# A change to a kernel

A Trainium2 kernel in Tile for eight cores. Each change is traced through the code before it is run; then its result is given, and at the end why.

## The inputs

From the reference program:

~~~python
D_MODEL = 1024
BATCH = 1
SEQ = 1024
DEPTH = 1
CHUNK = 64
D_MIX = D_MODEL
GDN_HEADS = 4
GDN_HEAD_DIM = 128
GDN_WIDTH = GDN_HEADS * GDN_HEAD_DIM
SC_WIDTH = D_MIX - GDN_WIDTH
SC_GROUPS = 8
GDN_CONV = 4
SC_CONV = 3
D_FF = -(-8 * D_MODEL // (3 * 256)) * 256
RMS_EPS = 1e-6
L2_EPS = 1e-6
Q_OFF = 0
K_OFF = GDN_WIDTH
V_OFF = 2 * GDN_WIDTH
Z_OFF = 3 * GDN_WIDTH
A_OFF = 4 * GDN_WIDTH
BETA_OFF = A_OFF + GDN_HEADS
SCB_OFF = BETA_OFF + GDN_HEADS
SCC_OFF = SCB_OFF + SC_WIDTH
SCH_OFF = SCC_OFF + SC_WIDTH
D_IN = SCH_OFF + SC_WIDTH
kernel_name = "hybrid_gdn_shortconv_adaln_block"
_drawn_inputs = setup_float32
def setup_float32(seed: int = 0) -> dict:
    key = jax.random.key(0)
    ks = jax.random.split(key, 20)
    f32 = jnp.float32
    nrm = lambda k, shape, scale: jax.random.normal(k, shape, f32) * scale
    dt = jnp.exp(jax.random.uniform(ks[8], (DEPTH, GDN_HEADS), f32, math.log(1e-3), math.log(1e-1)))
    return {
        "x": nrm(ks[0], (BATCH, SEQ, D_MODEL), 1.0),
        "c": nrm(ks[1], (BATCH, D_MODEL), 1.0),
        "w_ada": nrm(ks[2], (DEPTH, D_MODEL, 6 * D_MODEL), 0.5 * D_MODEL ** -0.5),
        "b_ada": nrm(ks[3], (DEPTH, 6 * D_MODEL), 0.02),
        "norm1_w": 1.0 + nrm(ks[4], (DEPTH, D_MODEL), 0.02),
        "w_in": nrm(ks[5], (DEPTH, D_MODEL, D_IN), D_MODEL ** -0.5),
        "conv_qkv_w": nrm(ks[6], (DEPTH, GDN_CONV, 3 * GDN_WIDTH), GDN_CONV ** -0.5),
        "A_log": jnp.log(jax.random.uniform(ks[7], (DEPTH, GDN_HEADS), f32, 1.0, 16.0)),
        "dt_bias": dt + jnp.log(-jnp.expm1(-dt)),
        "gdn_norm_w": 1.0 + nrm(ks[9], (DEPTH, GDN_HEAD_DIM), 0.02),
        "conv_short_w": nrm(ks[10], (DEPTH, SC_CONV, SC_WIDTH), SC_CONV ** -0.5),
        "w_out": nrm(ks[11], (DEPTH, D_MIX, D_MODEL), D_MIX ** -0.5),
        "norm2_w": 1.0 + nrm(ks[12], (DEPTH, D_MODEL), 0.02),
        "w_gate": nrm(ks[13], (DEPTH, D_MODEL, D_FF), D_MODEL ** -0.5),
        "w_up": nrm(ks[14], (DEPTH, D_MODEL, D_FF), D_MODEL ** -0.5),
        "w_down": nrm(ks[15], (DEPTH, D_FF, D_MODEL), D_FF ** -0.5),
        "norm_f_w": 1.0 + nrm(ks[16], (D_MODEL,), 0.02),
    }
def setup_float32(seed=0):
    import zlib
    import numpy as np
    out = dict(_drawn_inputs(seed))
    spreads = {}
    factors = {'norm1_w': 5.691, 'gdn_norm_w': 64.0, 'norm2_w': 53.549, 'norm_f_w': 8.744}
    for name, (base, spread) in spreads.items():
        noise = np.random.default_rng([zlib.crc32(name.encode()), seed]).standard_normal(out[name].shape)
        drawn = base * np.exp(spread * noise) if base else spread * noise
        out[name] = __import__('jax').numpy.asarray(drawn.astype(out[name].dtype))
    for name, factor in factors.items():
        out[name] = (out[name] * factor).astype(out[name].dtype)
    return out
def setup_inputs():
    return {k: jnp.asarray(v).astype(jnp.bfloat16) for k, v in setup_float32(0).items()}
~~~

## The kernel

This version passes the check below. Parts that the changes do not touch are left out, as marked.

~~~python
import numpy as np
import ml_dtypes
import concourse.bass as bass
from concourse import mybir
ACT = mybir.ActivationFunctionType
ALU = mybir.AluOpType
AX = mybir.AxisListType
BF = mybir.dt.bfloat16
F32 = mybir.dt.float32
P = 128
LEVELS = (1, 2, 4, 8, 16, 32, 64)
def input_shard_spec():
    eight = ("core_a", "core_b", "hbm")
    return {"w_ada": (None, eight, None), "c": (None, eight)}
def _constants():
    i = np.arange(P)
    r, c = i[:, None], i[None, :]
    upper = (r <= c).astype(np.float32)
    mats = [
        (r == c).astype(np.float32),
        upper,
        -upper,
# ... lines 23 to 29 left out
def kernel(tc, ins, outs):
    E_ = mybir.EngineType
    with tc.manual_schedule(engines={E_.PE, E_.Activation, E_.DVE, E_.Pool}):
        _body(tc, ins, outs)
def _body(tc, ins, outs):
    nc = tc.nc
    V, S, G, T = nc.vector, nc.scalar, nc.gpsimd, nc.tensor
    groups = [list(range(8))]
    with tc.sbuf_pool(name="sb", bufs=1) as sb, tc.sbuf_pool(name="wst", bufs=1) as wst, \
            tc.psum_pool(name="ps", bufs=1) as pp:
        def ps(shape, dt=F32):
            return pp.tile(shape, dt, name="g", tag="g", bufs=4)
        def bank(tag, shape, dt=F32):
            return pp.tile(shape, dt, name=tag, tag=tag, bufs=1)
        bulk = []
        def load(out, in_, after=None, depth=3):
            d = nc.sync.dma_start(out=out, in_=in_)
            for prev in ([bulk[-depth]] if len(bulk) >= depth else []) + ([after] if after is not None else []):
                tc.add_manual_dep(
                    d.ins, prev.ins.name,
                    mybir.DependencyInfo(mybir.DependencyClass.Sync, mybir.DependencyReason.DATA),
                    reason="bounded DMA queue",
                )
            bulk.append(d)
            return d
        S.preload_act_table_set("natural_log_exp_and_others")
        const_np = _constants()
        ncm = const_np.shape[1]
        cdram = nc.inline_tensor(const_np, name="cmats")
        cm = sb.tile([P, ncm], BF, name="cm")
        wa = wst.tile([P, 2048], BF, name="wa")
        nc.sync.dma_start(out=wa[:], in_=ins["w_ada"][0, :, 0:2048])
        ccol = sb.tile([P, 1], BF, name="ccol")
        S.dma_start(out=ccol[:], in_=ins["c"][0, :].rearrange("(p o) -> p o", o=1))
        S.dma_start(out=cm[:, 0:P], in_=cdram[:, 0:P])
        pid = nc.sync.partition_id()
        xt = sb.tile([P, 1024], BF, name="xt")
        nc.sync.dma_start(out=xt[:], in_=ins["x"][0, bass.ds(pid * P, P), :])
        xh = sb.tile([4, 1024], BF, name="xh")
        nc.sync.dma_start(out=xh[:], in_=ins["x"][0, bass.ds(((pid + 7) & 7) * P + 124, 4), :])
        par = sb.tile([P, P], BF, name="par")
        V.memset(par[:], 0.0)
        row = lambda ap: ap.rearrange("(r f) -> r f", f=P)
        S.dma_start(out=par[0:48, :], in_=row(ins["b_ada"][0]))
        S.dma_start(out=par[48:56, :], in_=row(ins["norm1_w"][0]))
        S.dma_start(out=par[64:112, :], in_=row(ins["conv_qkv_w"][0].rearrange("j n -> (j n)")))
        G.dma_start(out=par[56:64, :], in_=row(ins["norm2_w"][0]))
        G.dma_start(out=par[112:124, :], in_=row(ins["conv_short_w"][0].rearrange("j n -> (j n)")))
        G.dma_start(out=par[124:125, :], in_=ins["gdn_norm_w"][0:1, :])
        dta = sb.tile([P, 8], BF, name="dta")
        G.dma_start(out=dta[:, 0:4], in_=ins["dt_bias"][0:1, :].to_broadcast([P, 4]))
        G.dma_start(out=dta[:, 4:8], in_=ins["A_log"][0:1, :].to_broadcast([P, 4]))
        mask_dram = nc.inline_tensor(
            np.array([[0.0]] + [[1.0]] * 7, dtype=np.float32), name="hmask")
        hm = sb.tile([P, 1], F32, name="hm")
        nc.sync.dma_start(out=hm[:], in_=mask_dram[bass.ds(pid, 1), :].to_broadcast([P, 1]))
        win = ins["w_in"][0].rearrange("(k p) n -> p k n", p=P)
        wab = sb.tile([P, 8, 8], BF, name="wab")
        nc.sync.dma_start(out=wab[:], in_=win[:, :, 2048:2056])
        def wtile():
            return wst.tile([P, 8, 512], BF, name="win", tag="win", bufs=10)
        def load_win(c0, after=None):
            t = wtile()
            load(t[:, 0:4, :], win[:, 0:4, c0:c0 + 512], after)
            load(t[:, 4:8, :], win[:, 4:8, c0:c0 + 512], after)
            return t
        ones = sb.tile([P, P], BF, name="ones")
        V.memset(ones[:], 1.0)
        nones = sb.tile([P, P], BF, name="nones")
        V.memset(nones[:], -1.0)
        o128 = sb.tile([P, P], BF, name="o128")
        V.memset(o128[:], 1.0 / 128)
        o1024 = sb.tile([P, P], BF, name="o1024")
        V.memset(o1024[:], 1.0 / 1024)
        ceps = sb.tile([P, P], BF, name="ceps")
        V.memset(ceps[:], 2.0 ** -13)
        eps6 = sb.tile([P, 1], F32, name="eps6")
        V.memset(eps6[:], 1e-6)
        epsq = sb.tile([P, 1], F32, name="epsq")
        V.memset(epsq[:], 128e-12)
        mhalf = sb.tile([P, 4], F32, name="mhalf")
        V.memset(mhalf[:], -0.5)
        Q = sb.tile([P, 6, 2, 2, P], BF, name="Q", tag="big6")
        V.memset(Q[:], 0.0)
        Sl = sb.tile([P, 8, 64], BF, name="Sl")
        V.memset(Sl[:, 0, :], 0.0)
        def bc_h(m, n=4):
            return m.unsqueeze(1).to_broadcast([P, n, P])
        dump = bank("q1", [P, 4, P])
        def warm(n):
            for _ in range(n):
                T.matmul(dump[:], ones[:], bc_h(nones[:]), start=True, stop=True, skip_group_check=True)
        warm(7)
        ident = cm[:, 0:P]
        Um = cm[:, P:2 * P]
# ... lines 125 to 127 left out
        lvl = {s: cm[:, (5 + i) * P:(6 + i) * P] for i, s in enumerate(LEVELS)}
        ce = sb.tile([P, 1], F32, name="ce")
# ... lines 130 to 132 left out
        cact = sb.tile([P, 1], BF, name="cact")
        V.tensor_tensor(cact[:], ccol[:], ce[:], ALU.mult)
        def ada_send(pa, n, nm):
            st = sb.tile([P, n], F32, name=nm + "s")
            cp = V.tensor_copy(st[:], pa[:])
            al = sb.tile([P, 8, n], F32, name=nm + "a")
            with tc.collective(replica_groups=groups, shared_outs=[al[:]], sems=1) as cc:
                (rv,) = cc.sems
                inc = cc.remote_dma_broadcast_einops(al[:], st[:], remote_sem=rv, repeat="R p f -> S p R f")
                cc.wait_inc(rv, inc, acquire=[al[:]])
            return al, cp
        pa1 = ps([P, 16])
        for j in range(16):
            T.matmul(pa1[:, j:j + 1], wa[:, j * P:(j + 1) * P], cact[:], start=True, stop=True)
        al1, cp1 = ada_send(pa1, 16, "m1")
        w_k = load_win(512)
        load(cm[:, P:ncm], cdram[:, P:ncm], after=cp1)
        w_v = load_win(1024)
        w_q = load_win(0)
        wa2 = wtile()[:].rearrange("p k n -> p (k n)")
        load(wa2, ins["w_ada"][0, :, 2048:6144])
        w_z = load_win(1536)
        w_sc = load_win(2056 + 512)
        w_sh = load_win(2056 + 1024)
        w_sb = load_win(2056)
        nf = sb.tile([P, 1024], BF, name="nf")
        load(nf[:], ins["norm_f_w"].rearrange("(o n) -> o n", o=1).to_broadcast([P, 1024]))
        wo = [wtile(), wtile()]
        woutv = ins["w_out"][0].rearrange("(k p) n -> p k n", p=P)
        for hf in range(2):
            for kh in (1, 0):
                load(wo[hf][:, 4 * kh:4 * kh + 4, :], woutv[:, 4 * kh:4 * kh + 4, hf * 512:(hf + 1) * 512])
        scr = sb.tile([P, 1024], BF, name="scr")
        ssx = sb.tile([P, 2], F32, name="ssx")
        S.activation(scr[0:4, :], xh[:], ACT.Square, accum_out=ssx[0:4, 1:2])
        S.activation(scr[:], xt[:], ACT.Square, accum_out=ssx[:, 0:1])
        rsx = sb.tile([P, 2], F32, name="rsx")
        for i, n in ((1, 4), (0, P)):
            S.activation(rsx[0:n, i:i + 1], ssx[0:n, i:i + 1], ACT.Ln, scale=1.0 / 1024, bias=eps6[0:n])
            S.activation(rsx[0:n, i:i + 1], rsx[0:n, i:i + 1], ACT.Exp, scale=-0.5)
        nea = sb.tile([P, 4], F32, name="nea")
        S.activation(nea[:], dta[:, 4:8], ACT.Exp)
        pp_ = ps([P, P], BF)
        T.transpose(pp_[:], par[:], ident)
        parT = sb.tile([P, P], F32, name="parT")
        V.tensor_copy(parT[:], pp_[:])
        tap = sb.tile([P, 48], F32, name="tap")
        V.tensor_scalar(tap[:], parT[:, 64:112], 0.5, None, ALU.mult)
        warm(4)
        dgq = sb.tile([P, 3, 16, P], BF, name="dgq", tag="big12")
        dgs = sb.tile([P, 12, P], BF, name="dgs")
        def diag(gi, j, i, eng=V):
            c = j * 12 + gi * 4 + i
            if eng is S:
                S.activation(dgq[:, gi, j * 4 + i, :], ident, ACT.Copy, scale=tap[:, c:c + 1])
            else:
                eng.tensor_scalar(dgq[:, gi, j * 4 + i, :], ident, tap[:, c:c + 1], None, ALU.mult)
        xn = sb.tile([P, 1024], BF, name="xn", tag="n2")
# ... lines 191 to 195 left out
        for k in range(8):
            T.transpose(pt[k // 4][:, k % 4, 4:132], xn[:, k * P:(k + 1) * P], ident)
        warm(5)
        for j in range(2):
            for i in range(4):
                diag(1, j, i)
        for j in range(4):
            for i in range(4):
                diag(2, j, i, G)
        mod1 = sb.tile([P, 16], F32, name="mod1")
        V.tensor_reduce(out=mod1[:], in_=al1[:].rearrange("p r f -> p f r"), op=ALU.add, axis=AX.X)
        V.tensor_tensor(mod1[:], mod1[:], parT[:, 0:16], ALU.add)
        G1 = sb.tile([P, 8], F32, name="G1")
        V.scalar_tensor_tensor(G1[:], mod1[:, 8:16], 1.0, parT[:, 48:56], ALU.add, ALU.mult)
        hT = sb.tile([P, 8, 132], BF, name="hT")
        for k in (0, 4, 1, 5, 2, 6, 3, 7):
            if k < 4:
                V.tensor_scalar(hT[:, k, :], pt[0][:, k, :], G1[:, k:k + 1], mod1[:, k:k + 1], ALU.mult, ALU.add)
            else:
                S.activation(hT[:, k, :], pt[1][:, k - 4, :], ACT.Identity, scale=G1[:, k:k + 1], bias=mod1[:, k:k + 1])
        V.tensor_scalar(hT[:, :, 0:4], hT[:, :, 0:4], hm[:], None, ALU.mult)
        KO = (0, 4, 1, 5, 2, 6, 3, 7)
        def run(gen):
            for _ in gen:
                pass
        def g_mm(dst, w, i, halo):
            for n, k in enumerate(KO):
                T.matmul(dst, w[:, k, i * P:(i + 1) * P], hT[:, k, 0 if halo else 4:132], start=n == 0, stop=n == 7)
                if n == 3:
                    yield
        def g_proj_halo(w, o):
            for pr in range(2):
                t = ps([P, 2, 132])
                for i in range(2):
                    yield from g_mm(t[:, i, :], w, 2 * pr + i, True)
                    if i == 0:
                        yield
                if pr == 0:
                    S.activation(o[:, 0:2, :], t[:], ACT.Copy)
                else:
                    V.tensor_copy(o[:, 2:4, :], t[:])
                yield
        def g_proj_plain(w, t):
            for i in range(4):
                yield from g_mm(t[:, i, :], w, i, False)
                yield
        def conv_mm(t, psb, gi, i, ti):
            for j in range(4):
                T.matmul(t[:, ti, :], dgq[:, gi, j * 4 + i, :], psb[:, i, 1 + j:129 + j], start=j == 0, stop=j == 3)
        tht = [sb.tile([P, 4, P], F32, name=f"tht{i}") for i in range(2)]
        nth = [0]
        def silu2(o, t, n, scale):
            th = tht[nth[0] % 2]
            nth[0] += 1
            S.activation(th[:, 0:n, :], t, ACT.Tanh, scale=scale)
            V.scalar_tensor_tensor(o, th[:, 0:n, :], 1.0, t, ALU.add, ALU.mult)
        def g_conv_silu(psb, gi, o):
            t = ps([P, 4, P])
            for i in range(4):
                conv_mm(t, psb, gi, i, i)
                yield
            silu2(o[:], t[:], 4, 1.0)
            yield
# ... lines 259 to 261 left out
        ga = sb.tile([P, 4], F32, name="ga")
        V.tensor_tensor(ga[:], pab[:, 0:4], dta[:, 0:4], ALU.add)
        be = sb.tile([P, 4], F32, name="be")
        gm = sb.tile([P, 4], F32, name="gm")
        V.scalar_tensor_tensor(gm[:], ga[:], -1.0, ga[:], ALU.mult, ALU.max)
        S.activation(be[:], pab[:, 4:8], ACT.Exp, scale=-1.0)
        S.activation(gm[:], gm[:], ACT.Exp, scale=-1.0)
        for i in range(4):
            diag(1, 2, i)
        S.activation(gm[:], gm[:], ACT.Ln, bias=1.0)
        S.preload_act_table_set("exp_and_others")
        V.scalar_tensor_tensor(gm[:], ga[:], 0.0, gm[:], ALU.max, ALU.add)
        gf = sb.tile([P, 4], F32, name="gf")
        V.scalar_tensor_tensor(gf[:], gm[:], -1.0, nea[:], ALU.mult, ALU.mult)
        ghl = sb.tile([P, 2, 4], BF, name="ghl")
        V.tensor_copy(ghl[:, 0, :], gf[:])
        V.tensor_tensor(ghl[:, 1, :], gf[:], ghl[:, 0, :], ALU.subtract)
        gU = sb.tile([P, 2, 4, P], BF, name="gU")
        for i in range(2):
            V.tensor_tensor(gU[:, i], bc_h(Um), ghl[:, i, :].unsqueeze(2).to_broadcast([P, 4, P]), ALU.mult)
        for i in range(4):
            diag(1, 3, i)
        pk = sb.tile([P, 4, 132], BF, name="pk")
        run(g_proj_halo(w_k, pk))
        V.tensor_scalar(be[:], be[:], 1.0, None, ALU.add)
        beta = sb.tile([P, 4], F32, name="beta")
        V.reciprocal(beta[:], be[:])
        nbeta = sb.tile([P, 4], F32, name="nbeta")
        V.tensor_scalar(nbeta[:], beta[:], -1.0, None, ALU.mult)
        gb = [ghl[:, i, :].unsqueeze(2).to_broadcast([P, 4, P]) for i in range(2)]
        E = sb.tile([P, 4, P], BF, name="E")
        ET = sb.tile([P, 4, P], BF, name="ET")
        egcb = sb.tile([P, 4, P], BF, name="egcb")
        egct = sb.tile([P, 4], F32, name="egct")
        eglc = sb.tile([P, 4], F32, name="eglc")
        kT = sb.tile([P, 4, P], BF, name="kT")
        ksq = sb.tile([P, 4, P], BF, name="ksq")
        tk = []
        pD = bank("i0", [P, 4, P])
        T.matmul(pD[:], Um, gb[0], start=True, stop=False)
        T.matmul(pD[:], Um, gb[1], start=False, stop=False)
        T.matmul(pD[:], nones[:], gU[:, 0], start=False, stop=False)
        T.matmul(pD[:], nones[:], gU[:, 1], start=False, stop=False)
        T.matmul(pD[:], ident, bc_h(maskS), start=False, stop=True)
        for g in range(2):
            t = ps([P, 2, P])
            for i in range(2):
                conv_mm(t, pk, 1, 2 * g + i, i)
            tk.append(t)
        for g in range(2):
            hs = slice(2 * g, 2 * g + 2)
            silu2(kT[:, hs, :], tk[g][:], 2, 1.0)
            V.tensor_tensor(ksq[:, hs, :], kT[:, hs, :], kT[:, hs, :], ALU.mult)
        S.activation(E[:], pD[:], ACT.Exp)
        pDT = bank("q0", [P, 4, P])
        T.matmul(pDT[:], nU, gb[0], start=True, stop=False)
        T.matmul(pDT[:], nU, gb[1], start=False, stop=False)
        T.matmul(pDT[:], ones[:], gU[:, 0], start=False, stop=False)
        T.matmul(pDT[:], ones[:], gU[:, 1], start=False, stop=False)
        T.matmul(pDT[:], ident, bc_h(maskT), start=False, stop=True)
        pgc = bank("q1", [P, 4])
        T.matmul(pgc[:], Um, ghl[:, 0, :], start=True, stop=False)
        T.matmul(pgc[:], Um, ghl[:, 1, :], start=False, stop=True)
        nar = sb.tile([P, 4], F32, name="nar")
        s1 = sb.tile([P, 4], F32, name="s1")
        rec = sb.tile([P, 4], F32, name="rec")
        X = sb.tile([P, 4, P], BF, name="X")
        Xm = sb.tile([P, 7, 4, P], BF, name="Xm", tag="act7")
        pG, pss = [], []
        for g in range(2):
            t = ps([P, 2, P])
            for hh in range(2):
                h = 2 * g + hh
                T.matmul(t[:, hh, :], kT[:, h, :], kT[:, h, :], start=True, stop=True)
            pG.append(t)
        for g in range(2):
            t = bank(f"i{1 - g}", [P, 2])
            for hh in range(2):
                h = 2 * g + hh
                T.matmul(t[:, hh:hh + 1], ksq[:, h, :], ones[:, 0:1], start=True, stop=True)
            pss.append(t)
        S.activation(ET[:], pDT[:], ACT.Exp)
        S.activation(egct[:], pgc[:], ACT.Exp)
        TW = [sb.tile([P, 2, 2, P], BF, name=f"TW{g}") for g in range(2)]
        for g in range(2):
            hs = slice(2 * g, 2 * g + 2)
            V.tensor_scalar(s1[:, hs], pss[g][:], 1e-6, None, ALU.add)
            V.reciprocal(rec[:, hs], s1[:, hs])
            V.tensor_tensor(nar[:, hs], rec[:, hs], nbeta[:, hs], ALU.mult)
            for hh in range(2):
                h = 2 * g + hh
                V.scalar_tensor_tensor(X[:, h, :], pG[g][:, hh, :], nar[:, h:h + 1], E[:, h, :], ALU.mult, ALU.mult)
            V.tensor_tensor(Xm[:, 0, hs], X[:, hs], bc_h(lvl[1], 2), ALU.mult)
            V.tensor_tensor(Xm[:, 1, hs], X[:, hs], bc_h(lvl[2], 2), ALU.mult)
            V.tensor_tensor(TW[g][:, 0], Xm[:, 0, hs], bc_h(ident, 2), ALU.add)
        fillers = []
        def F(n):
            while n > 0 and fillers:
                try:
                    next(fillers[0])
                    n -= 1
                except StopIteration:
                    fillers.pop(0)
        vT = sb.tile([P, 4, P], BF, name="vT")
        qT = sb.tile([P, 4, P], BF, name="qT")
        pv = sb.tile([P, 4, 132], BF, name="pv")
        pq = sb.tile([P, 4, 132], BF, name="pq")
        ktok = sb.tile([P, 4, P], BF, name="ktok")
        nkw = sb.tile([P, 4, P], BF, name="nkw")
        kd = sb.tile([P, 4, P], BF, name="kd")
        vv = sb.tile([P, 4, P], BF, name="vv")
        narE = sb.tile([P, 4], F32, name="narE")
        br = sb.tile([P, 4], F32, name="br")
        eglI = sb.tile([P, 4, P], BF, name="eglI")
        qsq = sb.tile([P, 4, P], BF, name="qsq")
        qd = sb.tile([P, 4, P], BF, name="qd")
        attn = sb.tile([P, 4, P], BF, name="attn")
        zs = sb.tile([P, 4, P], BF, name="zs")
        yT = sb.tile([P, 8, P], BF, name="yT")
        pc = sb.tile([P, 4, 132], BF, name="pc")
        uc = sb.tile([P, 4, 132], BF, name="uc")
        sbb = sb.tile([P, 4, P], BF, name="sbb")
        xT = sb.tile([P, 8, P], BF, name="xT")
        box = {}
        def f_ktok():
            ptk = ps([P, 4, P], BF)
            for h in range(4):
                T.transpose(ptk[:, h, :], kT[:, h, :], ident)
            S.activation(ktok[:], ptk[:], ACT.Copy)
            yield
            pR = ps([P, 4, P])
            T.matmul(pR[:], ones[:], gU[:, 0], start=True, stop=False)
            T.matmul(pR[:], ones[:], gU[:, 1], start=False, stop=True)
            S.activation(egcb[:], pR[:], ACT.Exp)
            S.activation(eglc[:], pR[:, :, P - 1], ACT.Exp)
            yield
        def f_vv():
            ptv = ps([P, 4, P], BF)
            for h in range(4):
                T.transpose(ptv[:, h, :], vT[:, h, :], ident)
            yield
            V.tensor_tensor(vv[:], ptv[:], br[:].unsqueeze(2).to_broadcast([P, 4, P]), ALU.mult)
            yield
        def f_diagq():
            for j in range(4):
                for i in range(4):
                    diag(0, j, i, V)
                yield
        def f_attn():
            S.activation(qsq[:], qT[:], ACT.Square, scale=1.024)
            V.tensor_tensor(qd[:], qT[:], egcb[:], ALU.mult)
            pKQ = ps([P, 4, P])
            for h in range(4):
                T.matmul(pKQ[:, h, :], kT[:, h, :], qT[:, h, :], start=True, stop=True)
            V.tensor_tensor(attn[:], pKQ[:], ET[:], ALU.mult)
            yield
        def f_ada2():
            pa2 = ps([P, 32])
            for j in range(32):
                T.matmul(pa2[:, j:j + 1], wa2[:, j * P:(j + 1) * P], cact[:], start=True, stop=True)
                if j % 8 == 7:
                    yield
            box["al2"], _ = ada_send(pa2, 32, "m2")
            yield
        def f_z():
            t = ps([P, 4, P])
            yield from g_proj_plain(w_z, t)
            silu2(zs[:], t[:], 4, 0.5)
            V.tensor_scalar(zs[:], zs[:], parT[:, 124:125], 0.5, ALU.mult, ALU.mult)
            yield
        def f_sh():
            for pr in range(2):
                t = ps([P, 2, 132])
                for i in range(2):
                    yield from g_mm(t[:, i, :], w_sh, 2 * pr + i, True)
                    if i == 0:
                        yield
                V.tensor_tensor(uc[:, 2 * pr:2 * pr + 2, :], t[:], pc[:, 2 * pr:2 * pr + 2, :], ALU.mult)
                yield
        def f_sb():
            t = ps([P, 4, P])
            yield from g_proj_plain(w_sb, t)
            S.activation(sbb[:], t[:], ACT.Copy)
            yield
        def f_scconv():
            for j in range(12):
                V.tensor_scalar(dgs[:, j, :], ident, parT[:, 112 + j:113 + j], None, ALU.mult)
            t = ps([P, 4, P])
            for i in range(4):
                for j in range(3):
                    T.matmul(t[:, i, :], dgs[:, j * 4 + i, :], uc[:, i, 2 + j:130 + j], start=j == 0, stop=j == 2)
                yield
            V.tensor_tensor(yT[:, 4:8, :], t[:], sbb[:], ALU.mult)
            yield
        def f_xT():
            px = ps([P, 8, P], BF)
            for k in range(8):
                T.transpose(px[:, k, :], xt[:, k * P:(k + 1) * P], ident)
                if k % 4 == 3:
                    yield
            S.activation(xT[:], px[:], ACT.Copy)
            yield
        fillers += [g_proj_halo(w_v, pv), g_conv_silu(pv, 2, vT), f_vv(), f_diagq(),
                    g_proj_halo(w_q, pq), g_conv_silu(pq, 0, qT), f_attn(), f_ada2()]
        for g in range(2):
            hs = slice(2 * g, 2 * g + 2)
            q0 = bank(f"q{g}", [P, 2, P])
            for hh in range(2):
# ... lines 470 to 477 left out
        G.tensor_tensor(nkw[:], ktok[:], narE[:].unsqueeze(2).to_broadcast([P, 4, P]), ALU.mult)
        G.tensor_tensor(kd[:], ktok[:], ET[:, :, P - 1:P].to_broadcast([P, 4, P]), ALU.mult)
        G.tensor_tensor(eglI[:], bc_h(ident), eglc[:].unsqueeze(2).to_broadcast([P, 4, P]), ALU.mult)
        qb = [bank(f"q{g}", [P, 128]) for g in range(2)]
        ib = [bank(f"i{g}", [P, 256]) for g in range(2)]
        F(2)
        for li in range(1, 7):
            s = LEVELS[li]
            nb = 64 // s
            half = lambda ap, b: ap.rearrange("p (b t i) -> p b t i", t=2, i=s)[:, :, b, :]
            for g in range(2):
                qp = qb[g][:].rearrange("p (h b i) -> p h b i", h=2, i=s)
                for hh in range(2):
                    T.matmul(qp[:, hh], Xm[:, li, 2 * g + hh, :], half(TW[g][:, 1, hh, :], 1), start=True, stop=True)
                qall = Q[:, li - 1, g].rearrange("p h c -> p (h c)")
                S.activation(half(qall, 1), qb[g][:].rearrange("p (b i) -> p b i", i=s), ACT.Copy)
            F(2)
            for g in range(2):
                tw = TW[g]
                qs = Q[:, li - 1, g]
                tp = ib[g][:].rearrange("p (t h b i) -> p t h b i", t=2, h=2, i=s)
                if li < 6:
                    for hh in range(2):
                        T.matmul(tp[:, 1, hh], tw[:, 0, hh, :], half(qs[:, hh, :], 1), start=True, stop=True)
                for hh in range(2):
                    T.matmul(tp[:, 0, hh], qs[:, hh, :], half(tw[:, 0, hh, :], 0), start=True, stop=True)
                for t in ((1, 0) if li < 6 else (0,)):
                    dst = half(tw[:, t].rearrange("p h c -> p (h c)"), t)
                    src = ib[g][:, 128 * t:128 + 128 * t].rearrange("p (b i) -> p b i", i=s)
                    V.tensor_tensor(dst, dst, src, ALU.add)
            F(2)
        Pk = sb.tile([P, 4, P], BF, name="Pk")
# ... lines 510 to 517 left out
        ABs = sb.tile([P, 4, 2, 192], BF, name="ABs")
# ... lines 519 to 531 left out
        rx = sb.tile([P, 8, 192], BF, name="rx")
        def a2a(dst, src):
            with tc.collective(replica_groups=groups, shared_outs=[dst], sems=1) as cc:
                (rv,) = cc.sems
                inc = cc.remote_dma_broadcast_einops(dst, src, remote_sem=rv, rearrange="R P S F -> S P R F")
                cc.wait_inc(rv, inc, acquire=[dst])
        a2a(rx[:], ABs[:].rearrange("p h e f -> p (h e) f"))
        fillers += [f_z(), g_proj_halo(w_sc, pc), f_sh(), f_sb(), f_scconv()]
        F(1000)
        PA = sb.tile([P, 4, P], BF, name="PA")
# ... lines 542 to 546 left out
        identf = sb.tile([P, P], F32, name="identf")
        V.tensor_copy(identf[:], ident)
        oA = sb.tile([P, 4, P], BF, name="oA")
# ... lines 550 to 558 left out
        pW = [bank("i1", [P, 4, P]), ps([P, 4, P])]
        def f_wo():
            for m in range(8):
                for k in range(4, 8):
                    T.matmul(pW[m // 4][:, m % 4, :], wo[m // 4][:, k, (m % 4) * P:(m % 4 + 1) * P], yT[:, k, :],
                             start=(m % 4 == 0 and k == 4), stop=False, skip_group_check=True)
                yield
# ... lines 566 to 573 left out
        Sx = sb.tile([P, 8, 64], BF, name="Sx")
# ... lines 575 to 578 left out
        mod2 = sb.tile([P, 32], F32, name="mod2")
        V.tensor_reduce(out=mod2[:], in_=al2[:].rearrange("p r f -> p f r"), op=ALU.add, axis=AX.X)
        V.tensor_tensor(mod2[:], mod2[:], parT[:, 16:48], ALU.add)
        G2 = sb.tile([P, 8], F32, name="G2")
        V.scalar_tensor_tensor(G2[:], mod2[:, 16:24], 1.0, parT[:, 56:64], ALU.add, ALU.mult)
        sqo = sb.tile([P, 4, P], BF, name="sqo")
        rso = sb.tile([P, 4, P], F32, name="rso")
        zr = sb.tile([P, 4, P], BF, name="zr")
# ... lines 587 to 600 left out
        x1T = sb.tile([P, 8, P], F32, name="x1T", tag="big6")
        sq2 = sb.tile([P, 8, P], BF, name="sq2")
        pn2 = ps([P, P])
        for hf in range(2):
# ... lines 605 to 612 left out
        rs2 = sb.tile([P, P], F32, name="rs2")
        S.activation(rs2[:], pn2[:], ACT.Ln, bias=eps6[:])
        S.activation(rs2[:], rs2[:], ACT.Exp, scale=-0.5)
        xh2 = sb.tile([P, 8, P], BF, name="xh2", tag="n2")
        h2T = sb.tile([P, 8, P], BF, name="h2T")
# ... lines 618 to 643 left out
        act = sb.tile([P, 22, P], BF, name="act", tag="act7")
        sg = [sb.tile([P, 4, P], BF, name=f"sg{i}") for i in range(2)]
        pdn = [bank("i0", [P, 512]), bank("q0", [P, 512])]
        f3 = sb.tile([P, 3, 1024], F32, name="f3", tag="big12")
        x1t, g2b, x2 = f3[:, 0, :], f3[:, 1, :], f3[:, 2, :]
        def down(gi):
            f0, n = fgs[gi]
            for nn in range(2):
                for i in range(n):
                    f = f0 + i
                    T.matmul(pdn[nn][:], act[:, f, :], wds[gi][:, i, nn * 512:(nn + 1) * 512],
                             start=f == 0, stop=f == 21, skip_group_check=True)
        def token_major(q, which):
            t = bank("q1", [P, 512])
            for i in range(4):
                m = 4 * q + i
                src = x1T[:, m, :] if which == 0 else mod2[:, 24 + m:25 + m].to_broadcast([P, P])
                T.transpose(t[:, i * P:(i + 1) * P], src, identf[:])
            V.tensor_copy((x1t, g2b)[which][:, q * 512:(q + 1) * 512], t[:])
# ... lines 663 to 680 left out
        ssf = sb.tile([P, 2], F32, name="ssf")
        rsf = sb.tile([P, 1], F32, name="rsf")
# ... lines 683 to 690 left out
        of = sb.tile([P, 1024], BF, name="of")
        V.scalar_tensor_tensor(of[:], x2, rsf[:], nf[:], ALU.mult, ALU.mult)
        oall = sb.tile([P, 8, 1024], BF, name="oall")
        with tc.collective(replica_groups=groups, shared_outs=[oall[:]], sems=1) as cc:
            (rv,) = cc.sems
            inc = cc.remote_dma_broadcast_einops(oall[:], of[:], remote_sem=rv, repeat="R p f -> S p R f")
            cc.wait_inc(rv, inc, acquire=[oall[:]])
        nc.sync.dma_start(out=outs[0].rearrange("b (r p) f -> p (b r) f", p=P), in_=oall[:])
~~~

## The check

Each version is built for the chip and then run in the instruction-level simulator with its race detector on. The run must end, and the outputs must be finite and agree with the reference within bounds. A version can fail by a data race, a semaphore race, a deadlock, NaN or inf, wrong values, a read of memory that it has not written, or a refusal by the build. The simulator fills memory that was never written with NaN and refuses most reads of bytes that still belong to an earlier tile. Tile gives a tile its slot at its first write; tiles of one tag take their slots in the order in which the code first writes them, while other ready work may be reordered; a deadlock over slots is found when the kernel is built.

## Change 1, to the kernel above

~~~diff
--- before.py
+++ after.py
@@ -29,7 +29,7 @@
     return np.concatenate(mats, axis=1).astype(ml_dtypes.bfloat16)
 def kernel(tc, ins, outs):
     E_ = mybir.EngineType
-    with tc.manual_schedule(engines={E_.PE, E_.Activation, E_.DVE, E_.Pool}):
+    with tc.manual_schedule(engines={E_.PE, E_.Activation, E_.DVE, E_.Pool, E_.SP}):
         _body(tc, ins, outs)
 def _body(tc, ins, outs):
     nc = tc.nc
@@ -42,14 +42,16 @@
         def bank(tag, shape, dt=F32):
             return pp.tile(shape, dt, name=tag, tag=tag, bufs=1)
         bulk = []
-        def load(out, in_, after=None, depth=3):
+        def dep(d, prev):
+            tc.add_manual_dep(
+                d.ins, prev.ins.name,
+                mybir.DependencyInfo(mybir.DependencyClass.Sync, mybir.DependencyReason.DATA),
+                reason="bounded DMA queue",
+            )
+        def load(out, in_, depth=3):
             d = nc.sync.dma_start(out=out, in_=in_)
-            for prev in ([bulk[-depth]] if len(bulk) >= depth else []) + ([after] if after is not None else []):
-                tc.add_manual_dep(
-                    d.ins, prev.ins.name,
-                    mybir.DependencyInfo(mybir.DependencyClass.Sync, mybir.DependencyReason.DATA),
-                    reason="bounded DMA queue",
-                )
+            if len(bulk) >= depth:
+                dep(d, bulk[-depth])
             bulk.append(d)
             return d
         S.preload_act_table_set("natural_log_exp_and_others")
@@ -82,16 +84,14 @@
         mask_dram = nc.inline_tensor(
             np.array([[0.0]] + [[1.0]] * 7, dtype=np.float32), name="hmask")
         hm = sb.tile([P, 1], F32, name="hm")
-        nc.sync.dma_start(out=hm[:], in_=mask_dram[bass.ds(pid, 1), :].to_broadcast([P, 1]))
         win = ins["w_in"][0].rearrange("(k p) n -> p k n", p=P)
         wab = sb.tile([P, 8, 8], BF, name="wab")
-        nc.sync.dma_start(out=wab[:], in_=win[:, :, 2048:2056])
         def wtile():
             return wst.tile([P, 8, 512], BF, name="win", tag="win", bufs=10)
-        def load_win(c0, after=None):
+        def load_win(c0, depth=3):
             t = wtile()
-            load(t[:, 0:4, :], win[:, 0:4, c0:c0 + 512], after)
-            load(t[:, 4:8, :], win[:, 4:8, c0:c0 + 512], after)
+            load(t[:, 0:4, :], win[:, 0:4, c0:c0 + 512], depth)
+            load(t[:, 4:8, :], win[:, 4:8, c0:c0 + 512], depth)
             return t
         ones = sb.tile([P, P], BF, name="ones")
         V.memset(ones[:], 1.0)
@@ -145,39 +145,49 @@
         for j in range(16):
             T.matmul(pa1[:, j:j + 1], wa[:, j * P:(j + 1) * P], cact[:], start=True, stop=True)
         al1, cp1 = ada_send(pa1, 16, "m1")
-        w_k = load_win(512)
-        load(cm[:, P:ncm], cdram[:, P:ncm], after=cp1)
+        w_k = wtile()
+        for k in (0, 2, 4, 6):
+            d = nc.sync.dma_start(out=w_k[:, k:k + 2, :], in_=win[:, k:k + 2, 512:1024])
+            if k == 2:
+                nc.sync.dma_start(out=hm[:], in_=mask_dram[bass.ds(pid, 1), :].to_broadcast([P, 1]))
+                nc.sync.dma_start(out=wab[:], in_=win[:, :, 2048:2056])
+            if k > 2:
+                dep(d, cp1)
+                bulk.append(d)
+        load(cm[:, P:ncm], cdram[:, P:ncm])
         w_v = load_win(1024)
         w_q = load_win(0)
-        wa2 = wtile()[:].rearrange("p k n -> p (k n)")
-        load(wa2, ins["w_ada"][0, :, 2048:6144])
         w_z = load_win(1536)
         w_sc = load_win(2056 + 512)
-        w_sh = load_win(2056 + 1024)
-        w_sb = load_win(2056)
+        w_sh = load_win(2056 + 1024, 2)
+        wa2 = wtile()[:].rearrange("p k n -> p (k n)")
+        for hf in range(2):
+            load(wa2[:, 2048 * hf:2048 * hf + 2048], ins["w_ada"][0, :, 2048 + 2048 * hf:4096 + 2048 * hf], 2)
+        w_sb = load_win(2056, 2)
         nf = sb.tile([P, 1024], BF, name="nf")
         load(nf[:], ins["norm_f_w"].rearrange("(o n) -> o n", o=1).to_broadcast([P, 1024]))
         wo = [wtile(), wtile()]
         woutv = ins["w_out"][0].rearrange("(k p) n -> p k n", p=P)
         for hf in range(2):
             for kh in (1, 0):
-                load(wo[hf][:, 4 * kh:4 * kh + 4, :], woutv[:, 4 * kh:4 * kh + 4, hf * 512:(hf + 1) * 512])
+                load(wo[hf][:, 4 * kh:4 * kh + 4, :], woutv[:, 4 * kh:4 * kh + 4, hf * 512:(hf + 1) * 512], 2)
         scr = sb.tile([P, 1024], BF, name="scr")
         ssx = sb.tile([P, 2], F32, name="ssx")
-        S.activation(scr[0:4, :], xh[:], ACT.Square, accum_out=ssx[0:4, 1:2])
-        S.activation(scr[:], xt[:], ACT.Square, accum_out=ssx[:, 0:1])
+        pp_ = ps([P, P], BF)
+        T.transpose(pp_[:], par[:], ident)
+        parT = sb.tile([P, P], F32, name="parT")
+        S.activation(parT[:], pp_[:], ACT.Copy)
+        tap = sb.tile([P, 48], F32, name="tap")
+        G.tensor_scalar(tap[:], parT[:, 64:112], 0.5, None, ALU.mult)
+        scrh = sb.tile([4, 1024], BF, name="scrh")
+        S.activation(scrh[:], xh[:], ACT.Square, accum_out=ssx[0:4, 1:2])
+        V.scalar_tensor_tensor(scr[:], xt[:], 1.0, xt[:], ALU.mult, ALU.mult, accum_out=ssx[:, 0:1])
         rsx = sb.tile([P, 2], F32, name="rsx")
         for i, n in ((1, 4), (0, P)):
             S.activation(rsx[0:n, i:i + 1], ssx[0:n, i:i + 1], ACT.Ln, scale=1.0 / 1024, bias=eps6[0:n])
             S.activation(rsx[0:n, i:i + 1], rsx[0:n, i:i + 1], ACT.Exp, scale=-0.5)
         nea = sb.tile([P, 4], F32, name="nea")
         S.activation(nea[:], dta[:, 4:8], ACT.Exp)
-        pp_ = ps([P, P], BF)
-        T.transpose(pp_[:], par[:], ident)
-        parT = sb.tile([P, P], F32, name="parT")
-        V.tensor_copy(parT[:], pp_[:])
-        tap = sb.tile([P, 48], F32, name="tap")
-        V.tensor_scalar(tap[:], parT[:, 64:112], 0.5, None, ALU.mult)
         warm(4)
         dgq = sb.tile([P, 3, 16, P], BF, name="dgq", tag="big12")
         dgs = sb.tile([P, 12, P], BF, name="dgs")
@@ -196,12 +206,16 @@
         for k in range(8):
             T.transpose(pt[k // 4][:, k % 4, 4:132], xn[:, k * P:(k + 1) * P], ident)
         warm(5)
-        for j in range(2):
-            for i in range(4):
-                diag(1, j, i)
+        for i in range(4):
+            diag(1, 0, i, S)
+        for i in range(2):
+            diag(1, 1, i)
         for j in range(4):
             for i in range(4):
                 diag(2, j, i, G)
+        for j in range(2):
+            for i in range(4):
+                diag(0, j, i, G)
         mod1 = sb.tile([P, 16], F32, name="mod1")
         V.tensor_reduce(out=mod1[:], in_=al1[:].rearrange("p r f -> p f r"), op=ALU.add, axis=AX.X)
         V.tensor_tensor(mod1[:], mod1[:], parT[:, 0:16], ALU.add)
@@ -214,6 +228,10 @@
             else:
                 S.activation(hT[:, k, :], pt[1][:, k - 4, :], ACT.Identity, scale=G1[:, k:k + 1], bias=mod1[:, k:k + 1])
         V.tensor_scalar(hT[:, :, 0:4], hT[:, :, 0:4], hm[:], None, ALU.mult)
+        for i in range(2, 4):
+            diag(1, 1, i)
+        for i in range(4):
+            diag(1, 2, i, S)
         KO = (0, 4, 1, 5, 2, 6, 3, 7)
         def run(gen):
             for _ in gen:
@@ -223,17 +241,17 @@
                 T.matmul(dst, w[:, k, i * P:(i + 1) * P], hT[:, k, 0 if halo else 4:132], start=n == 0, stop=n == 7)
                 if n == 3:
                     yield
-        def g_proj_halo(w, o):
+        def g_proj_halo(w, o, e0=S, e1=V):
             for pr in range(2):
                 t = ps([P, 2, 132])
                 for i in range(2):
                     yield from g_mm(t[:, i, :], w, 2 * pr + i, True)
                     if i == 0:
                         yield
-                if pr == 0:
-                    S.activation(o[:, 0:2, :], t[:], ACT.Copy)
+                if (e0, e1)[pr] is S:
+                    S.activation(o[:, 2 * pr:2 * pr + 2, :], t[:], ACT.Copy)
                 else:
-                    V.tensor_copy(o[:, 2:4, :], t[:])
+                    V.tensor_copy(o[:, 2 * pr:2 * pr + 2, :], t[:])
                 yield
         def g_proj_plain(w, t):
             for i in range(4):
@@ -266,8 +284,6 @@
         V.scalar_tensor_tensor(gm[:], ga[:], -1.0, ga[:], ALU.mult, ALU.max)
         S.activation(be[:], pab[:, 4:8], ACT.Exp, scale=-1.0)
         S.activation(gm[:], gm[:], ACT.Exp, scale=-1.0)
-        for i in range(4):
-            diag(1, 2, i)
         S.activation(gm[:], gm[:], ACT.Ln, bias=1.0)
         S.preload_act_table_set("exp_and_others")
         V.scalar_tensor_tensor(gm[:], ga[:], 0.0, gm[:], ALU.max, ALU.add)
@@ -277,12 +293,12 @@
         V.tensor_copy(ghl[:, 0, :], gf[:])
         V.tensor_tensor(ghl[:, 1, :], gf[:], ghl[:, 0, :], ALU.subtract)
         gU = sb.tile([P, 2, 4, P], BF, name="gU")
-        for i in range(2):
-            V.tensor_tensor(gU[:, i], bc_h(Um), ghl[:, i, :].unsqueeze(2).to_broadcast([P, 4, P]), ALU.mult)
         for i in range(4):
             diag(1, 3, i)
         pk = sb.tile([P, 4, 132], BF, name="pk")
-        run(g_proj_halo(w_k, pk))
+        run(g_proj_halo(w_k, pk, V, S))
+        V.tensor_tensor(gU[:, 0], bc_h(Um), ghl[:, 0, :].unsqueeze(2).to_broadcast([P, 4, P]), ALU.mult)
+        V.tensor_tensor(gU[:, 1], bc_h(Um), ghl[:, 1, :].unsqueeze(2).to_broadcast([P, 4, P]), ALU.mult)
         V.tensor_scalar(be[:], be[:], 1.0, None, ALU.add)
         beta = sb.tile([P, 4], F32, name="beta")
         V.reciprocal(beta[:], be[:])
@@ -297,6 +313,18 @@
         kT = sb.tile([P, 4, P], BF, name="kT")
         ksq = sb.tile([P, 4, P], BF, name="ksq")
         tk = []
+        vT = sb.tile([P, 4, P], BF, name="vT")
+        pv = sb.tile([P, 4, 132], BF, name="pv")
+        gv = g_proj_halo(w_v, pv)
+        def step(gen, n):
+            for _ in range(n):
+                next(gen, None)
+        step(gv, 2)
+        for g in range(2):
+            t = ps([P, 2, P])
+            for i in range(2):
+                conv_mm(t, pk, 1, 2 * g + i, i)
+            tk.append(t)
         pD = bank("i0", [P, 4, P])
         T.matmul(pD[:], Um, gb[0], start=True, stop=False)
         T.matmul(pD[:], Um, gb[1], start=False, stop=False)
@@ -304,56 +332,51 @@
         T.matmul(pD[:], nones[:], gU[:, 1], start=False, stop=False)
         T.matmul(pD[:], ident, bc_h(maskS), start=False, stop=True)
         for g in range(2):
-            t = ps([P, 2, P])
-            for i in range(2):
-                conv_mm(t, pk, 1, 2 * g + i, i)
-            tk.append(t)
-        for g in range(2):
             hs = slice(2 * g, 2 * g + 2)
             silu2(kT[:, hs, :], tk[g][:], 2, 1.0)
             V.tensor_tensor(ksq[:, hs, :], kT[:, hs, :], kT[:, hs, :], ALU.mult)
         S.activation(E[:], pD[:], ACT.Exp)
+        step(gv, 3)
+        pgc = bank("q1", [P, 4])
+        T.matmul(pgc[:], Um, ghl[:, 0, :], start=True, stop=False)
+        T.matmul(pgc[:], Um, ghl[:, 1, :], start=False, stop=True)
+        S.activation(egct[:], pgc[:], ACT.Exp)
+        nar = sb.tile([P, 4], F32, name="nar")
+        s1 = sb.tile([P, 4], F32, name="s1")
+        rec = sb.tile([P, 4], F32, name="rec")
+        X = sb.tile([P, 4, P], BF, name="X")
+        Xm = sb.tile([P, 7, 4, P], BF, name="Xm", tag="act7")
+        pG = []
+        for g in range(2):
+            t = ps([P, 2, P])
+            for hh in range(2):
+                h = 2 * g + hh
+                T.matmul(t[:, hh, :], kT[:, h, :], kT[:, h, :], start=True, stop=True)
+            pG.append(t)
+        pss = bank("i1", [P, 4])
+        for h in range(4):
+            T.matmul(pss[:, h:h + 1], ksq[:, h, :], ones[:, 0:1], start=True, stop=True)
+        Gn = sb.tile([P, 4, P], BF, name="Gn")
+        TW = [sb.tile([P, 2, 2, P], BF, name=f"TW{g}") for g in range(2)]
+        V.tensor_scalar(s1[:], pss[:], 1e-6, None, ALU.add)
+        V.reciprocal(rec[:], s1[:])
+        V.tensor_tensor(nar[:], rec[:], nbeta[:], ALU.mult)
+        for h in range(4):
+            S.activation(Gn[:, h, :], pG[h // 2][:, h % 2, :], ACT.Copy, scale=nar[:, h:h + 1])
+        for g in range(2):
+            hs = slice(2 * g, 2 * g + 2)
+            V.tensor_tensor(X[:, hs], Gn[:, hs], E[:, hs], ALU.mult)
+            V.tensor_tensor(Xm[:, 0, hs], X[:, hs], bc_h(lvl[1], 2), ALU.mult)
+            V.tensor_tensor(Xm[:, 1, hs], X[:, hs], bc_h(lvl[2], 2), ALU.mult)
+            V.tensor_tensor(TW[g][:, 0], Xm[:, 0, hs], bc_h(ident, 2), ALU.add)
+        step(gv, 100)
         pDT = bank("q0", [P, 4, P])
         T.matmul(pDT[:], nU, gb[0], start=True, stop=False)
         T.matmul(pDT[:], nU, gb[1], start=False, stop=False)
         T.matmul(pDT[:], ones[:], gU[:, 0], start=False, stop=False)
         T.matmul(pDT[:], ones[:], gU[:, 1], start=False, stop=False)
         T.matmul(pDT[:], ident, bc_h(maskT), start=False, stop=True)
-        pgc = bank("q1", [P, 4])
-        T.matmul(pgc[:], Um, ghl[:, 0, :], start=True, stop=False)
-        T.matmul(pgc[:], Um, ghl[:, 1, :], start=False, stop=True)
-        nar = sb.tile([P, 4], F32, name="nar")
-        s1 = sb.tile([P, 4], F32, name="s1")
-        rec = sb.tile([P, 4], F32, name="rec")
-        X = sb.tile([P, 4, P], BF, name="X")
-        Xm = sb.tile([P, 7, 4, P], BF, name="Xm", tag="act7")
-        pG, pss = [], []
-        for g in range(2):
-            t = ps([P, 2, P])
-            for hh in range(2):
-                h = 2 * g + hh
-                T.matmul(t[:, hh, :], kT[:, h, :], kT[:, h, :], start=True, stop=True)
-            pG.append(t)
-        for g in range(2):
-            t = bank(f"i{1 - g}", [P, 2])
-            for hh in range(2):
-                h = 2 * g + hh
-                T.matmul(t[:, hh:hh + 1], ksq[:, h, :], ones[:, 0:1], start=True, stop=True)
-            pss.append(t)
         S.activation(ET[:], pDT[:], ACT.Exp)
-        S.activation(egct[:], pgc[:], ACT.Exp)
-        TW = [sb.tile([P, 2, 2, P], BF, name=f"TW{g}") for g in range(2)]
-        for g in range(2):
-            hs = slice(2 * g, 2 * g + 2)
-            V.tensor_scalar(s1[:, hs], pss[g][:], 1e-6, None, ALU.add)
-            V.reciprocal(rec[:, hs], s1[:, hs])
-            V.tensor_tensor(nar[:, hs], rec[:, hs], nbeta[:, hs], ALU.mult)
-            for hh in range(2):
-                h = 2 * g + hh
-                V.scalar_tensor_tensor(X[:, h, :], pG[g][:, hh, :], nar[:, h:h + 1], E[:, h, :], ALU.mult, ALU.mult)
-            V.tensor_tensor(Xm[:, 0, hs], X[:, hs], bc_h(lvl[1], 2), ALU.mult)
-            V.tensor_tensor(Xm[:, 1, hs], X[:, hs], bc_h(lvl[2], 2), ALU.mult)
-            V.tensor_tensor(TW[g][:, 0], Xm[:, 0, hs], bc_h(ident, 2), ALU.add)
         fillers = []
         def F(n):
             while n > 0 and fillers:
@@ -362,9 +385,7 @@
                     n -= 1
                 except StopIteration:
                     fillers.pop(0)
-        vT = sb.tile([P, 4, P], BF, name="vT")
         qT = sb.tile([P, 4, P], BF, name="qT")
-        pv = sb.tile([P, 4, 132], BF, name="pv")
         pq = sb.tile([P, 4, 132], BF, name="pq")
         ktok = sb.tile([P, 4, P], BF, name="ktok")
         nkw = sb.tile([P, 4, P], BF, name="nkw")
@@ -403,9 +424,9 @@
             V.tensor_tensor(vv[:], ptv[:], br[:].unsqueeze(2).to_broadcast([P, 4, P]), ALU.mult)
             yield
         def f_diagq():
-            for j in range(4):
+            for j in range(2, 4):
                 for i in range(4):
-                    diag(0, j, i, V)
+                    diag(0, j, i, S if i % 2 else V)
                 yield
         def f_attn():
             S.activation(qsq[:], qT[:], ACT.Square, scale=1.024)
@@ -461,8 +482,8 @@
                     yield
             S.activation(xT[:], px[:], ACT.Copy)
             yield
-        fillers += [g_proj_halo(w_v, pv), g_conv_silu(pv, 2, vT), f_vv(), f_diagq(),
-                    g_proj_halo(w_q, pq), g_conv_silu(pq, 0, qT), f_attn(), f_ada2()]
+        fillers += [g_conv_silu(pv, 2, vT), f_diagq(), f_vv(),
+                    g_proj_halo(w_q, pq), g_conv_silu(pq, 0, qT), f_attn(), f_z(), g_proj_halo(w_sc, pc), f_sh(), f_ada2()]
         for g in range(2):
             hs = slice(2 * g, 2 * g + 2)
             q0 = bank(f"q{g}", [P, 2, P])
@@ -478,33 +499,36 @@
         G.tensor_tensor(nkw[:], ktok[:], narE[:].unsqueeze(2).to_broadcast([P, 4, P]), ALU.mult)
         G.tensor_tensor(kd[:], ktok[:], ET[:, :, P - 1:P].to_broadcast([P, 4, P]), ALU.mult)
         G.tensor_tensor(eglI[:], bc_h(ident), eglc[:].unsqueeze(2).to_broadcast([P, 4, P]), ALU.mult)
-        qb = [bank(f"q{g}", [P, 128]) for g in range(2)]
-        ib = [bank(f"i{g}", [P, 256]) for g in range(2)]
+        qb = [bank(f"q{g}", [P, 256]) for g in range(2)]
+        ib = [bank(f"i{g}", [P, 128]) for g in range(2)]
         F(2)
         for li in range(1, 7):
             s = LEVELS[li]
             nb = 64 // s
             half = lambda ap, b: ap.rearrange("p (b t i) -> p b t i", t=2, i=s)[:, :, b, :]
             for g in range(2):
-                qp = qb[g][:].rearrange("p (h b i) -> p h b i", h=2, i=s)
+                qp = qb[g][:, 0:128].rearrange("p (h b i) -> p h b i", h=2, i=s)
                 for hh in range(2):
                     T.matmul(qp[:, hh], Xm[:, li, 2 * g + hh, :], half(TW[g][:, 1, hh, :], 1), start=True, stop=True)
                 qall = Q[:, li - 1, g].rearrange("p h c -> p (h c)")
-                S.activation(half(qall, 1), qb[g][:].rearrange("p (b i) -> p b i", i=s), ACT.Copy)
+                S.activation(half(qall, 1), qb[g][:, 0:128].rearrange("p (b i) -> p b i", i=s), ACT.Copy)
             F(2)
             for g in range(2):
                 tw = TW[g]
                 qs = Q[:, li - 1, g]
-                tp = ib[g][:].rearrange("p (t h b i) -> p t h b i", t=2, h=2, i=s)
+                tpw = ib[g][:].rearrange("p (h b i) -> p h b i", h=2, i=s)
+                tpt = qb[g][:, 128:256].rearrange("p (h b i) -> p h b i", h=2, i=s)
                 if li < 6:
                     for hh in range(2):
-                        T.matmul(tp[:, 1, hh], tw[:, 0, hh, :], half(qs[:, hh, :], 1), start=True, stop=True)
+                        T.matmul(tpw[:, hh], tw[:, 0, hh, :], half(qs[:, hh, :], 1), start=True, stop=True)
                 for hh in range(2):
-                    T.matmul(tp[:, 0, hh], qs[:, hh, :], half(tw[:, 0, hh, :], 0), start=True, stop=True)
-                for t in ((1, 0) if li < 6 else (0,)):
-                    dst = half(tw[:, t].rearrange("p h c -> p (h c)"), t)
-                    src = ib[g][:, 128 * t:128 + 128 * t].rearrange("p (b i) -> p b i", i=s)
-                    V.tensor_tensor(dst, dst, src, ALU.add)
+                    T.matmul(tpt[:, hh], ident, half(tw[:, 0, hh, :], 0), start=True, stop=False)
+                    T.matmul(tpt[:, hh], qs[:, hh, :], half(tw[:, 0, hh, :], 0), start=False, stop=True)
+                if li < 6:
+                    dst = half(tw[:, 1].rearrange("p h c -> p (h c)"), 1)
+                    V.tensor_tensor(dst, dst, ib[g][:].rearrange("p (b i) -> p b i", i=s), ALU.add)
+                S.activation(half(tw[:, 0].rearrange("p h c -> p (h c)"), 0),
+                             qb[g][:, 128:256].rearrange("p (b i) -> p b i", i=s), ACT.Copy)
             F(2)
         Pk = sb.tile([P, 4, P], BF, name="Pk")
         for g in range(2):
@@ -536,7 +560,7 @@
                 inc = cc.remote_dma_broadcast_einops(dst, src, remote_sem=rv, rearrange="R P S F -> S P R F")
                 cc.wait_inc(rv, inc, acquire=[dst])
         a2a(rx[:], ABs[:].rearrange("p h e f -> p (h e) f"))
-        fillers += [f_z(), g_proj_halo(w_sc, pc), f_sh(), f_sb(), f_scconv()]
+        fillers += [f_sb(), f_scconv()]
         F(1000)
         PA = sb.tile([P, 4, P], BF, name="PA")
         tpa = ps([P, 4, P])
~~~

### Trace

1. Hunks in order.
 - Engine set: SP joins the manually ordered engines.
 - `load` loses `after`; `dep` is split out.
 - The `hm` and `wab` DMAs move; `load_win` takes a depth.
 - `w_k` comes in four pieces; `wa2` moves behind `w_sh` in tag `win` (bufs=10).
 - `pp_`, `parT`, `tap` move earlier, and `parT` and `tap` change engine; new tile `scrh`; V squares `xt` with `accum_out`.
 - `diag` calls are spread over S, V and G.
 - `g_proj_halo` gets engine arguments; the `gU` writes move.
 - `gv` is stepped by hand; `tk`, `pD`, `pgc`, `pG` are reordered; `pss` becomes one `i1` tile; new tile `Gn`; `pDT` comes later.
 - `f_diagq` covers j=2,3; the filler list is reordered.
 - `qb` is [P,256], `ib` is [P,128]; the half-0 update goes through an identity matmul and an S copy.
 - The later filler list shrinks.

2. SP order. Can an early SP DMA wait on a later one? `if k > 2: dep(d, cp1)` makes pieces k=4 and k=6 wait for the V copy of `pa1`. That copy needs `wa` (earlier on SP) and `ccol`, which comes on the S queue. `hm` and `wab` are issued inside `if k == 2`, before the first waiting piece. Every other `dep` points back at `bulk[-depth]`. No cycle appears in the printed lines.

3. `win` slots: w_k, w_v, w_q, w_z, w_sc, w_sh, wa2, w_sb, wo[0], wo[1] make ten tiles for ten slots. Pieces of `w_k` cover k 0-1, 2-3, 4-5, 6-7. The two `wa2` halves cover 0-2047 and 2048-4095 against w_ada columns 2048-6143. All bytes have a writer.

4. `diag` coverage. Group 1: j=0 on S, j=1 i=0,1 then i=2,3 on V, j=2 on S, j=3 on V. Group 2: all 16 on G. Group 0: j=0,1 on G, j=2,3 in `f_diagq`, listed before `g_conv_silu(pq, 0, qT)`. That is 48 of 48. G reads only SBUF (`ident`, `tap`), so its lack of a PSUM port does not matter. S reads `pp_` in PSUM for `parT`, which is legal.

5. `V.scalar_tensor_tensor(..., accum_out=ssx[:, 0:1])`: the accumulator target is F32, and S writes the other column. Whether this builder call accepts the argument and sums by addition is not shown; the Trainium skill does not say for this instruction.

6. Tag `g`, four slots. `step(gv, 2)` opens gv0 with its first half finished; then come tk0 and tk1. From pk0, the sequence of first writes is pk0, pk1, gv0, tk0, tk1, gv1, pG0, pG1.
 - tk1 waits for the V copy of pk0 and gv1 for the S copy of pk1.
 - pG0 reads what `silu2` of tk0 wrote to `kT`, and pG1 what `silu2` of tk1 wrote, so by then the slots of tk0 and tk1 are free for them.
 - Each of those readers is emitted earlier in the code. `step(gv, 100)` ends gv1 before the fillers. No wait points forward.

7. Banks: `pD` holds i0 until `E`; `pss` takes i1; `pgc` takes q1 after `dump`; `pDT` takes q0. The later `ib` and `qb` follow reads already emitted. `gU` is written before `pD` reads it, `egct` before the filler phase.

8. Level loop, li=1, s=2: nb=32, 2*32*2=128, so the `qp`, `tpw` and `tpt` views fit 128 columns each. li=3 (s=8): nb=8, also 128. li=6 (s=64): nb=1, and only `tpt` runs.
 - Does `start=True` on `tpt` damage `qp` in the same bank? The Trainium skill's PSUM page says first_mm clears bits and not data over the bank, and `qp` groups are already stopped.
 - For hh=0 the identity matmul starts and the `qs` matmul adds; hh=1 then clears bits, but hh=0 needs none any more. The sum is the old half plus the update, which matches the removed V add. S copies it back after `tpw` has read `tw[:, 0]`.
 - The identity matmul does not use `qs`, so it could meet S reading columns 0:128 of that bank; Tile serializes two engines on one bank of a tensor, which closes it.

9. Fillers: `f_vv` now starts at the eighth resume and its V operation is the ninth. `br` is written in left-out lines, so that order cannot be checked. `pc` is filled before `f_sh`. `f_ada2` is finished at the latest by `F(1000)`, before `mod2` reads `al2`.

10. SBUF space. Two tiles are new: `scrh` ([4,1024] BF, 2048 bytes on every partition) and `Gn` (1024). Does the total still fit? Both pools stay open, so each tag counts once. Small tiles are taken as 32 bytes.
 - `wst`: wa 4096 + 10*8192 = 86016.
 - `cm` 3072 (12 matrices by the `lvl` indices), xt and xh 4096, par 256, wab 128, five constant tiles 1280, small ones 192: 9024.
 - Q 6144, Sl 1024, ce/cact/m1s 128, m1a 512, nf and scr 4096, small 96, parT 512, tap 192: running 21728.
 - dgq/f3 12288, dgs 3072, xn/xh2 2048, mod1 and G1 96, hT 2112, tht 4096, gate scalars 160, gU 2048: 47648.
 - pk 1056, beta pair 64, E/ET/egcb 3072, egct/eglc 64, kT/ksq 2048, nar/s1/rec 96, X 1024, Xm/act 7168, TW 2048: 64288.
 - vT/qT 2048, pv/pq 2112, ktok/nkw/kd/vv 4096, narE/br 64, eglI 1024, qsq/qd/attn/zs 4096, yT 2048, pc/uc 2112, sbb 1024, xT 2048: 84960.
 - m2s/m2a 1152, Pk 1024, ABs and rx 6144, PA 1024, identf 512, oA 1024, Sx 1024, mod2/G2 160: 97024.
 - sqo/rso/zr 4096, sq2 2048, rs2 512, h2T 2048, sg 2048, ssf/rsf 64, of 2048, oall 16384: 126272.
 - Before the change: 126272 + 86016 = 212288. After it: 215360.

11. The Trainium skill's SBUF page gives 224 KiB active less 16 KiB of descriptor scratch, about 208 KiB, that is 212992 bytes. The kernel issues DMAs from G, so the scratch is in use. The earlier version fits with 704 bytes to spare; the new one is over by 2368. Padding of the small tiles adds well under 1 KiB, so it does not close the gap. Any tile in left-out lines only adds to the sum. No removed line frees a tile: `scr` is kept, `Gn` shares no tag, and `pss` was PSUM.

12. Weighing. Ordering, PSUM groups, slots and coverage close on printed lines. `accum_out` on V and the place of `br` stay unshown. The space sum is the only fault that holds on every schedule, and it is met when the pools are laid out, before any run. The margin rests on the approximate 208 KiB figure. The forecast is a build refusal for lack of SBUF.

Verdict before the run: the build refuses it (chance of passing: 36 in 100).

### Result

The version was refused by the build.

~~~text
ValueError: Not enough space for pool "wst" with 84 kb per partition, max_allocated=0 in MemoryType.SB. There was 81.53125 kb per partition left
Pool allocated at kernel.py:48
~~~

## Trying a fix

Steps 10 and 11 found it. `wst` asks 84 kb and 81.53125 are left: 2528 bytes short. `scrh` (2048) and `Gn` (1024) add 3072, so giving both shared space is enough. `sq2` and `sqo`, equal in size and first written much later, can lend theirs.

~~~diff
--- before.py
+++ after.py
@@ -180,6 +180,6 @@
         tap = sb.tile([P, 48], F32, name="tap")
         G.tensor_scalar(tap[:], parT[:, 64:112], 0.5, None, ALU.mult)
-        scrh = sb.tile([4, 1024], BF, name="scrh")
-        S.activation(scrh[:], xh[:], ACT.Square, accum_out=ssx[0:4, 1:2])
+        scrh = sb.tile([P, 1024], BF, name="scrh", tag="sqw")
+        S.activation(scrh[0:4, :], xh[:], ACT.Square, accum_out=ssx[0:4, 1:2])
         V.scalar_tensor_tensor(scr[:], xt[:], 1.0, xt[:], ALU.mult, ALU.mult, accum_out=ssx[:, 0:1])
         rsx = sb.tile([P, 2], F32, name="rsx")
@@ -357,5 +357,5 @@
         for h in range(4):
             T.matmul(pss[:, h:h + 1], ksq[:, h, :], ones[:, 0:1], start=True, stop=True)
-        Gn = sb.tile([P, 4, P], BF, name="Gn")
+        Gn = sb.tile([P, 4, P], BF, name="Gn", tag="gnsq")
         TW = [sb.tile([P, 2, 2, P], BF, name=f"TW{g}") for g in range(2)]
         V.tensor_scalar(s1[:], pss[:], 1e-6, None, ALU.add)
@@ -606,5 +606,5 @@
         G2 = sb.tile([P, 8], F32, name="G2")
         V.scalar_tensor_tensor(G2[:], mod2[:, 16:24], 1.0, parT[:, 56:64], ALU.add, ALU.mult)
-        sqo = sb.tile([P, 4, P], BF, name="sqo")
+        sqo = sb.tile([P, 4, P], BF, name="sqo", tag="gnsq")
         rso = sb.tile([P, 4, P], F32, name="rso")
         zr = sb.tile([P, 4, P], BF, name="zr")
@@ -624,5 +624,5 @@
             V.tensor_tensor(yT[:, hs, :], pO[g][:], zr[:, hs, :], ALU.mult)
         x1T = sb.tile([P, 8, P], F32, name="x1T", tag="big6")
-        sq2 = sb.tile([P, 8, P], BF, name="sq2")
+        sq2 = sb.tile([P, 8, P], BF, name="sq2", tag="sqw")
         pn2 = ps([P, P])
         for hf in range(2):
~~~

The pair in each tag has equal bytes, so 3072 bytes leave the total and 84.53125 kb remain for the 84 kb of `wst`. `scrh` is never read and `Gn` is last read for `X`, long before `sq2` and `sqo` are written, so no slot wait points forward. The build now gets past the layout; `accum_out` on V, the place of `br` and the loads in left-out lines remain untested, and are the main risk. Chance of passing: 77 in 100.

The patched version passed the check.

The run confirms that the pools now fit; the patched version was not run on a chip. The patch cures the fault for the check. It orders `sq2` behind `scrh` and `sqo` behind `Gn`, and keeps the whole change. Neither sharing was run alone, but neither frees 2528 bytes. For `scrh` the shared space need not come from a tag: `scr[0:4, :]`, as before the change, would free the same 2048 bytes.

## Why change 1 failed

A pool must fit in what the pools before it leave of a partition, as the message says. The allocator reserves a tile's bytes on all partitions, even for 4 rows. Before the change 544 bytes were spare: the square of `xh` went into `scr[0:4, :]`, and `X` was computed straight from `pG` in PSUM, with no tile between.

On a chip. The build refuses this version, so no program exists and nothing reaches a chip.

The trace in hindsight. Steps 10 and 11 decided it, by adding up both pools and comparing with about 208 KiB.

Two numbers of step 11 are false. "704 bytes to spare" should be 544, and "over by 2368" should be 2528. The cause is in step 11's limit, not in step 10's sum: the `sb` share after the change is 215360 less 86016, or 129344, while the message, taken with 208 KiB usable, implies 129504, 160 more. Step 8's "only `tpt` runs" at li=6 is false as worded: the `qp` matmuls run at every level, and only `tpw` is skipped there.

The patched version, which keeps `accum_out` on V and the filler order, settles the doubts of steps 5 and 9 as far as the check goes. Step 11's limit rested on an approximate figure, with which the message and step 10's sum agree to within 160 bytes.

To carry over. When a change adds SBUF tiles with new tags to a kernel whose pools nearly fill a partition, add up every tag in bytes, its largest tile times its `bufs`, counting a 4-row tile at its full free size, against about 208 KiB.
